# A change to a kernel

A Trainium2 kernel in raw Bass. Each change is traced through the code before it is run; then its result is given, and at the end why.

## The inputs

From the reference program:

~~~python
D_MODEL = 1024
BATCH = 1
SEQ = 256
DEPTH = 1
DEC_BATCH = 1
DEC_SEQ = 1024
PAST_LEN = 512
GRID_W = 64
HEAD_DIM = 64
ATTN_SCALE = HEAD_DIM ** -0.5
EPS = 1e-6
NA_HEADS = 8
NA_WIDTH = NA_HEADS * HEAD_DIM
NA_KH = 8
NA_KW = 16
NA_QCB = 16
NA_KCB = 32
NA_NCB = GRID_W // NA_QCB
WA_Q_HEADS = 8
WA_KV_HEADS = 2
WA_GROUP = WA_Q_HEADS // WA_KV_HEADS
WA_WIDTH = WA_Q_HEADS * HEAD_DIM
WA_KV_WIDTH = WA_KV_HEADS * HEAD_DIM
WINDOW = 128
WA_BLOCK = 128
ROPE_HALF = HEAD_DIM // 2
ROPE_BASE = 10000.0
IN_SPLITS = (NA_WIDTH, NA_WIDTH, NA_WIDTH, NA_WIDTH,
             WA_WIDTH, WA_KV_WIDTH, WA_KV_WIDTH, WA_WIDTH,
             D_MODEL, D_MODEL)
D_IN = 4 * NA_WIDTH + 2 * WA_WIDTH + 2 * WA_KV_WIDTH + 2 * D_MODEL
kernel_name = "hybrid_natten_swa_diffusion_step"
_drawn_inputs = setup_inputs
def setup_inputs(seed: int = 0) -> dict:
    key = jax.random.key(seed)
    ks = jax.random.split(key, 20)
    f32 = jnp.float32
    nrm = lambda k, shp, s: jax.random.normal(k, shp, f32) * s
    return {
        "x_prompt": nrm(ks[0], (BATCH, SEQ, D_MODEL), 1.0),
        "x_sample": nrm(ks[1], (DEC_BATCH, DEC_SEQ, D_MODEL), 1.0),
        "cache_a_k": nrm(ks[2], (DEC_BATCH, DEPTH, PAST_LEN, NA_HEADS, HEAD_DIM), 1.0),
        "cache_a_v": nrm(ks[3], (DEC_BATCH, DEPTH, PAST_LEN, NA_HEADS, HEAD_DIM), 1.0),
        "cache_b_k": nrm(ks[4], (DEC_BATCH, DEPTH, PAST_LEN, WA_KV_HEADS, HEAD_DIM), 1.0),
        "cache_b_v": nrm(ks[5], (DEC_BATCH, DEPTH, PAST_LEN, WA_KV_HEADS, HEAD_DIM), 1.0),
        "c": nrm(ks[6], (DEC_BATCH, D_MODEL), 1.0),
        "c_ctx": nrm(ks[7], (D_MODEL,), 1.0),
        "w_ada": nrm(ks[8], (DEPTH, D_MODEL, 3 * D_MODEL), D_MODEL ** -0.5),
        "b_ada": nrm(ks[9], (DEPTH, 3 * D_MODEL), 0.02),
        "w_in": nrm(ks[10], (DEPTH, D_MODEL, D_IN), D_MODEL ** -0.5),
        "rpb_a": nrm(ks[11], (DEPTH, NA_HEADS, 2 * NA_KH - 1, 2 * NA_KW - 1), 0.1),
        "sink_b": nrm(ks[12], (DEPTH, WA_Q_HEADS), 0.5),
        "w_br_a": nrm(ks[13], (DEPTH, NA_WIDTH, D_MODEL), NA_WIDTH ** -0.5),
        "w_br_b": nrm(ks[14], (DEPTH, WA_WIDTH, D_MODEL), WA_WIDTH ** -0.5),
        "w_out": nrm(ks[15], (DEPTH, D_MODEL, D_MODEL), D_MODEL ** -0.5),
        "final_norm_g": 1.0 + nrm(ks[16], (D_MODEL,), 0.02),
    }
def setup_inputs(seed=0):
    import zlib
    import numpy as np
    out = dict(_drawn_inputs(seed))
    spreads = {}
    factors = {'cache_a_k': 3.364,
     'cache_a_v': 3.015,
     'cache_b_k': 3.808,
     'cache_b_v': 3.406,
     'rpb_a': 64.0,
     'sink_b': 28.856,
     'final_norm_g': 8.197}
    for name, (base, spread) in spreads.items():
        noise = np.random.default_rng([zlib.crc32(name.encode()), seed]).standard_normal(out[name].shape)
        drawn = base * np.exp(spread * noise) if base else spread * noise
        out[name] = __import__('jax').numpy.asarray(drawn.astype(out[name].dtype))
    for name, factor in factors.items():
        out[name] = (out[name] * factor).astype(out[name].dtype)
    return out
~~~

## The kernel

This version passes the check below. Parts that the changes do not touch are left out, as marked.

~~~python
from contextlib import ExitStack
import numpy as np
import concourse.bass as bass
from concourse import mybir
F32 = mybir.dt.float32
F32R = mybir.dt.float32r
ALU = mybir.AluOpType
ACT = mybir.ActivationFunctionType
AX = mybir.AxisListType
P = 128
D = 1024
KD = D // P
# ... lines 13 to 17 left out
ROWS = LAT // GRID_W
NA_HEADS, NA_KH, NA_KW = 8, 8, 16
# ... lines 20 to 27 left out
PAIRS = 4
# ... lines 29 to 35 left out
GPP = 3
UNITS = [(0, 0, 512), (0, 512, 384), (0, 896, 384), (1, 0, 384), (1, 384, 384), (1, 768, 512),
         (2, 0, 384), (2, 384, 384), (2, 768, 256), (2, 1024, 256)]
NU = len(UNITS)
ENDS = [3, 6, 10]
STEPS = 9
# ... lines 42 to 44 left out
CHUNKS_ALL = PAIRS * (NCHUNK["a"] + NCHUNK["b"])
# ... lines 46 to 50 left out
def front(nc, io, block, left, right, right_later, ident, scol, hm, wv, wkb, wt, wraw, craw, w_in, w_hi, w_lo):
    def sem(name):
        return nc.alloc_semaphore(name=name)
# ... lines 54 to 78 left out
    ENDS = [7, 6]
    small_in, ident_in, const_set, table_in = (sem(n) for n in ("small_in", "ident_in", "const_set", "table_in"))
    x_in = [sem(f"x_in{g}") for g in range(3)]
    ring_in = [sem(f"ring_in{i}") for i in range(RING)]
    silu_done, scl_done, mod_hi, mod_lo, ada_used, mod_mm, mod_row, mod_col, mod_ready = (
        sem(n) for n in ("silu_done", "scl_done", "mod_hi", "mod_lo", "ada_used", "mod_mm", "mod_row", "mod_col", "mod_ready"))
    sq_done, rms_done, rstd_done, xn_done, xt_done = (
        sem(n) for n in ("sq_done", "rms_done", "rstd_done", "xn_done", "xt_done"))
    h_done, hi_done, lo_done, wv_hi, wv_lo, wk_hi, wk_lo = (
        sem(n) for n in ("h_done", "hi_done", "lo_done", "wv_hi", "wv_lo", "wk_hi", "wk_lo"))
    k_mm, k_raw, k_swp, k_cos, k_sin, k_rot, k_hi, k_lo, k_copy = (
        sem(n) for n in ("k_mm", "k_raw", "k_swp", "k_cos", "k_sin", "k_rot", "k_hi", "k_lo", "k_copy"))
    mm_done, v_hi, v_lo, v_copy, out_done = (sem(n) for n in ("v_mm", "v_hi", "v_lo", "v_copy", "out_done"))
    v_out = [sem(f"v_out{i}") for i in range(4)]
    wg_in = [sem(f"wg_in{i}") for i in range(2)]
    g_acc, g_mm, g_row = (sem(n) for n in ("g_acc", "g_mm", "g_row"))
# ... lines 95 to 107 left out
    def mod_part(j, part):
        return hm[:, part, j, 0:D]
# ... lines 110 to 115 left out
    def wgate(kg):
        return (gw, craw)[kg % 2]
# ... lines 118 to 120 left out
    def _(sp):
# ... lines 122 to 125 left out
        def load_ada(half, k):
# ... lines 127 to 129 left out
            sp.dma_start(ring(n), io["w_ada"][k * P:(k + 1) * P, half * D:(half + 1) * D]).then_inc(ring_in[n % RING], 16)
# ... lines 131 to 139 left out
        def load_gate(kg):
            if kg >= 2:
                sp.wait_ge(g_acc, 2 * (kg - 1))
            sp.dma_start(wgate(kg)[:, :], io["w_ada"][kg * P:(kg + 1) * P, 2 * D:3 * D]).then_inc(wg_in[kg % 2], 16)
        def load_tile(n):
            src = (io["w_gate"][0], io["w_q"][0], io["w_ka"][0])[n]
            if n > 0:
                sp.wait_ge(w_lo, n)
            sp.dma_start(wraw[:, :], src).then_inc(w_in, 16)
# ... lines 149 to 337 left out
    def _(act):
# ... lines 339 to 345 left out
        def root(g):
            t0, n = XG[g]
            act.wait_ge(sq_done, t0 + n)
            act.activation(rms[:, t0:t0 + n], ss[:, t0:t0 + n], ACT.Sqrt, bias=epsc[:, 0:1], scale=1.0 / D
# ... lines 350 to 372 left out
        def value(u):
# ... lines 374 to 381 left out
            if u in TILE_AT:
                i = TILE_AT.index(u)
                act.wait_ge(w_in, 16 * (i + 1))
                if i == 2:
                    act.wait_ge(g_mm, 1)
                act.activation(wt[:, TILE_SLOT[i], 0, :], wraw[:, :], ACT.Copy, scale=KEY_SCALE if i == 2 else 1.0
# ... lines 388 to 441 left out
    def _(dve):
# ... lines 443 to 488 left out
        def value(u):
# ... lines 490 to 492 left out
            if u in TILE_AT:
                i = TILE_AT.index(u)
                dve.wait_ge(w_hi, i + 1)
                dve.scalar_tensor_tensor(out=wt[:, TILE_SLOT[i], 1, :], in0=wraw[:, :],
# ... lines 497 to 582 left out
def pairs(nc, io, block, hm, ident, wt, wraw, craw, w_in, w_hi, w_lo, tiles, own, counts, earlier_stage, branch, f=None):
    A = branch == "a"
    def sem(name):
        return nc.alloc_semaphore(name=f"{name}_{branch}")
    q1, q2, kk, kc, pr, pt, ost, otmp = (tiles[n] for n in ("q1", "q2", "kk", "kc", "pr", "pt", "ost", "otmp"))
    gst = craw[:, :].rearrange("p (u c) -> p u c", u=2)
# ... lines 589 to 598 left out
    PROJ = 2 if A else 1
    TILES = PROJ + GPP
    SLOT = [0, 1, 2, 0, 1] if A else [0, 2, 1, 2]
    BEFORE = 3 if A else 3 + 5 * PAIRS
# ... lines 603 to 609 left out
    NG = PROJ * 3
# ... lines 611 to 622 left out
    (craw_in, c_split, ckh, cvh, s_done, m_done, exp_done, r_done, p_done, t_done, hi_done, lo_done, pva_done,
     pvb_done, ot_done, o_done, d_done, g_done) = (counts[n] for n in COUNTS)
    g_out = [counts["g_out0"], counts["g_out1"]]
    proj_done, xa, xd, x_used = sem("proj_done"), sem("xa"), sem("xd"), sem("x_used")
    vw_in, m1_done, o_out = sem("vw_in"), sem("m1_done"), sem("o_out")
    if A:
        comb_in = [sem("comb_in0"), sem("comb_in1")]
        ko_done, ko_out, q2_zero = (sem(n) for n in ("ko_done", "ko_out", "q2_zero"))
        stored, v_lo = earlier_stage
    else:
        const_in, band_in, kk_in, m3_done, esk_done, den_done = (
            sem(n) for n in ("const_in", "band_in", "kk_in", "m3_done", "esk_done", "den_done"))
        r_raw, r_swp, r_cos, r_sin, r_rot, nsk_done = (
            sem(n) for n in ("r_raw", "r_swp", "r_cos", "r_sin", "r_rot", "nsk_done"))
        o_out_a, ko_out_a = earlier_stage
    sink_in = counts["sink_in"]
    base = 0 if A else PAIRS
# ... lines 640 to 643 left out
    def chunk_base(p):
        return (0 if A else PAIRS * NCHUNK["a"]) + p * NCHUNK[branch]
# ... lines 646 to 685 left out
    def turns(eng, body):
        for p in range(PAIRS):
            body(p, not A and p == PAIRS - 1)
    def fresh(p):
        return A or p % 2 == 0
    def loads(p):
        return p if A else PAIRS + p // 2
    @block.sync
    def _(sp):
        if A:
            sp.dma_start(sink[:, :], io["sink"].to_broadcast([P, 8])).then_inc(sink_in, 16)
        else:
            sp.wait_ge(m_done, 2 * STEPS * PAIRS)
            sp.dma_start(cos[:, :], io["cos"]).then_inc(const_in, 16)
            sp.dma_start(sin[:, :], io["sin"]).then_inc(const_in, 16)
        def body(p, last):
            pb = p + base
            def load_tile(n):
                i, ahead, _ = SPLITS[n]
                q = p + ahead
                if last and ahead:
                    src = io["w_br"][n // 2]
                elif i >= PROJ:
                    src = io["w_gate"][(q + base) * GPP + (i - PROJ)]
                elif i == 1:
                    src = io["w_ka"][q]
                else:
                    src = io["w_q"][q + base]
                sp.wait_ge(w_lo, p * TILES + BEFORE + n)
                sp.dma_start(wraw[:, :], src).then_inc(w_in, 16)
            def load_caches():
                for slot in range(2):
                    sp.wait_ge(g_out[slot], pb * (NU // 2) * 16)
                sp.dma_start(craw[:, 0:PAST], io["ck" + branch][p]).then_inc(craw_in, 16)
                sp.dma_start(craw[:, PAST:PAST + 4 * CH * HD], io["cv" + branch][p]).then_inc(craw_in, 16)
# ... lines 721 to 751 left out
            if last:
                sp.wait_ge(x_used, p * NG + NG)
                sp.wait_ge(o_out_a, PAIRS * 16)
                sp.wait_ge(o_out, p * 32)
# ... lines 756 to 773 left out
    def _(pe):
        def body(p, last):
# ... lines 776 to 842 left out
            def weighted(s, half):
# ... lines 844 to 847 left out
                if half == 0:
                    pe.wait_ge(o_done, pb * STEPS + s)
# ... lines 850 to 897 left out
    def _(act):
# ... lines 899 to 903 left out
        def body(p, last):
            pb = p + base
            def split_keys():
                act.wait_ge(craw_in, (loads(p) + 1) * 32)
                for h in range(2):
                    r0 = HD * h
                    act.activation(kc[r0:r0 + HD, h, :], craw[r0:r0 + HD, 0:PAST], ACT.Copy,
                                   scale=QSCALE if A else 1.0).then_inc(ckh, 1)
            def split_values():
                act.activation(vc[:, :, :, 0:HD],
                               craw[:, PAST:PAST + 4 * CH * HD].rearrange("p (b h c) -> p b h c", h=CH, c=HD),
# ... lines 915 to 982 left out
            def gate(u):
# ... lines 984 to 989 left out
            def tile_high(n):
                i = SPLITS[n][0] if not (last and n == 3) else 2
                act.wait_ge(w_in, (p * TILES + BEFORE + n + 1) * 16)
                if A:
                    sem, value = [(proj_done, p * NG + 3), (proj_done, p * NG + 6), (d_done, pb * NU + ENDS[0]),
                                  (d_done, pb * NU + ENDS[1]), (d_done, pb * NU + ENDS[2])][n]
                else:
                    sem, value = [(d_done, pb * NU), (proj_done, p * NG + 3), (d_done, pb * NU + ENDS[0]),
                                  (d_done, pb * NU + ENDS[1 if last else 2])][n]
                act.wait_ge(sem, value)
                act.activation(wt[:, SLOT[i], 0, :], wraw[:, :], ACT.Copy, scale=KEY_SCALE if A and i == 1 else 1.0
# ... lines 1001 to 1005 left out
            def low_half(s):
# ... lines 1007 to 1010 left out
                act.wait_ge(o_done, pb * STEPS + s)
# ... lines 1012 to 1028 left out
            for s in range(STEPS + 1):
                if s == STEPS:
                    gate(s)
# ... lines 1032 to 1037 left out
                if s < STEPS:
                    gate(s)
# ... lines 1040 to 1046 left out
                if last and s == 5:
                    act.wait_ge(o_done, pb * STEPS + 3)
                    act.dma_start(io["o_d"][pb, :, 0:2 * P], ost[:, 0:2 * P]).then_inc(o_out, 16)
# ... lines 1050 to 1056 left out
            if not A:
                act.wait_ge(o_done, pb * STEPS + STEPS - 1)
                t0 = 2 * P if last else 0
                act.dma_start(io["o_d"][pb, :, t0:LAT - P], ost[:, t0:LAT - P]).then_inc(o_out, 16)
# ... lines 1061 to 1065 left out
            act.wait_ge(o_done, (pb + 1) * STEPS)
            t0 = 0 if A else LAT - P
            act.dma_start(io["o_d"][pb, :, t0:TOK], ost[:, t0:TOK]).then_inc(o_out, 16)
        turns(act, body)
    @block.vector
    def _(dve):
# ... lines 1072 to 1078 left out
        def body(p, last):
# ... lines 1080 to 1082 left out
            def split_keys():
                for h in range(2):
                    r0, r1 = HD * h, HD * (1 - h)
                    dve.wait_ge(ckh, loads(p) * 2 + h + 1)
                    dve.scalar_tensor_tensor(out=kc[r1:r1 + HD, h, :], in0=craw[r0:r0 + HD, 0:PAST],
                                             scalar=QSCALE if A else 1.0, in1=kc[r0:r0 + HD, h, :].bitcast(F32),
                                             op0=ALU.mult, op1=ALU.subtract).then_inc(c_split, 1)
            def split_values():
                dve.wait_ge(cvh, loads(p) + 1)
                dve.tensor_tensor(vc[:, :, :, HD:],
                                  craw[:, PAST:PAST + 4 * CH * HD].rearrange("p (b h c) -> p b h c", h=CH, c=HD),
# ... lines 1094 to 1226 left out
            def tile_low(n):
                i = SPLITS[n][0] if not (last and n == 3) else 2
                dve.wait_ge(w_hi, p * TILES + BEFORE + n + 1)
                if A and i == 1:
                    dve.scalar_tensor_tensor(out=wt[:, SLOT[i], 1, :], in0=wraw[:, :], scalar=KEY_SCALE,
                                             in1=wt[:, SLOT[i], 0, :].bitcast(F32), op0=ALU.mult, op1=ALU.subtract
                                             ).then_inc(w_lo, 1)
                else:
                    dve.tensor_tensor(wt[:, SLOT[i], 1, :], wraw[:, :], wt[:, SLOT[i], 0, :].bitcast(F32), ALU.subtract
                                      ).then_inc(w_lo, 1)
            def tile_lows(s):
                for n, (_, _, at) in enumerate(SPLITS):
                    if (LAST_AT if last and n == 3 else at) == s:
                        tile_low(n)
            def add_halves(s):
                dve.wait_ge(ot_done, pb * STEPS + s + 1)
                if s == 0:
                    if not A:
                        dve.wait_ge(o_out_a, PAIRS * 16)
                    dve.wait_ge(o_out, p * (O_STORES * 16))
                if s == 0:
                    for h in range(2):
                        c = slice(2 * h * P, 2 * (h + 1) * P)
                        last = dve.tensor_tensor(ost[HD * h:HD * h + HD, LAT:TOK], o_ps[0:HD, c], otmp[0:HD, c], ALU.add)
                    last.then_inc(o_done, 1)
                elif A:
                    h, j = (s - 1) // 4, (s - 1) % 4
                    dst = grid(ost[HD * h:HD * h + HD, :], 0, ROWS, 2 * CW * j, 2 * CW).rearrange("p r (t c) -> p t r c", t=2)
                    dve.tensor_tensor(dst, o_ps[0:HD, 0:2 * P].rearrange("p (t r c) -> p t r c", t=2, c=CW),
                                      otmp[0:HD, 0:2 * P].rearrange("p (t r c) -> p t r c", t=2, c=CW), ALU.add
                                      ).then_inc(o_done, 1)
                else:
                    for t in range(2):
                        last = dve.tensor_tensor(ost[HD * t:HD * t + HD, (s - 1) * P:s * P],
                                                 o_ps[0:HD, t * P:(t + 1) * P], otmp[0:HD, t * P:(t + 1) * P], ALU.add)
                    last.then_inc(o_done, 1)
            for n in range(NG):
                if n == 1 and fresh(p):
                    split_keys()
                if n == 1 and A:
                    split_values()
                if n == PROMPT_AT:
                    prompt_minima()
                projected(n)
                if n == PROMPT_AT:
                    normalise(0)
            if not A and fresh(p):
                split_values()
            for s in range(STEPS + 1):
                if 0 < s < STEPS:
                    minima(s)
                if 2 <= s < STEPS:
                    add_halves(s - 2)
                if s > 0:
                    low(s - 1, range(min(2, chunks[s - 1])))
                if s == STEPS:
                    add_halves(s - 2)
                if 0 < s < STEPS:
                    normalise(s)
                if s > 0:
                    low(s - 1, range(2, chunks[s - 1]))
                if s < STEPS:
                    tile_lows(s)
                if last and 3 <= s < 6:
                    first_gated(dve, f, s - 3)
            if last:
                first_gated(dve, f, 3)
            add_halves(STEPS - 1)
            if last:
                tile_low_f(dve, f, 2)
            if not last:
                tile_lows(STEPS)
        turns(dve, body)
    return o_out, (ko_out if A else x_used)
# ... lines 1301 to 1317 stand in the diff
    dve.tensor_tensor(weight(f, m, 1), weight_raw(f, m), weight(f, m, 0).bitcast(F32), ALU.subtract
                      ).then_inc(f["w_lo"], 1)
def load_first(sp, f, io, n):
    for which, d in enumerate(("gates_d", "o_d")):
        sp.dma_start(f["oz0"][:, n, which, :, :], io[d][2 * n:2 * n + 2, :, 0:CT].rearrange("b p t -> p b t")
                     ).then_inc(f["first_in"][n], 16)
def first_silu(act, f, n):
    act.wait_ge(f["first_in"][n], 32)
    act.activation(f["oz0"][:, n, 0, :, :], f["oz0"][:, n, 0, :, :], ACT.Silu).then_inc(f["silu_done"], 1)
def first_gated(dve, f, n):
    oz0, og = f["oz0"], f["og"]
    dve.wait_ge(f["silu_done"], n + 1)
    dve.tensor_tensor(oz0[:, n, 1, :, :], oz0[:, n, 1, :, :], oz0[:, n, 0, :, :], ALU.mult).then_inc(f["og_prod"], 1)
    dve.wait_ge(f["og_prod"], n + 1)
    dve.tensor_copy(og[:, n, 0, :, :], oz0[:, n, 1, :, :]).then_inc(f["og_hi"], 1)
    dve.wait_ge(f["og_hi"], n + 1)
    dve.tensor_tensor(og[:, n, 1, :, :], oz0[:, n, 1, :, :], og[:, n, 0, :, :].bitcast(F32), ALU.subtract
                      ).then_inc(f["og_lo"], 1)
def finish_tables(nc, own):
# ... lines 1337 to 1343 stand in the diff
    return f
def finish(nc, io, block, f, counts, w_lo, o_out_a, ko_out, o_out, x_used):
    def sem(name):
        return nc.alloc_semaphore(name=f"{name}_f")
    og, oz, oz0, gt, tp, mg, x, y, gate, gain = (
        f[n] for n in ("og", "oz", "oz0", "gt", "tp", "mg", "x", "y", "gate", "gain"))
    ss, rms, rstd, epsc = (f[n] for n in ("ss", "rms", "rstd", "epsc"))
    b_ps, y_ps, wb, wo = f["b_ps"], f["y_ps"], f["wb"], f["wo"]
    w_in = f["w_in"]
    silu_done, og_prod, og_hi, og_lo = f["silu_done"], f["og_prod"], f["og_hi"], f["og_lo"]
    s_done, m_done, exp_done, c_split, lo_done, o_done, g_done, pvb_done = (
        counts[n] for n in ("s_done", "m_done", "exp_done", "c_split", "lo_done", "o_done", "g_done", "pvb_done"))
    g_out = [counts["g_out0"], counts["g_out1"]]
    oz_in = f["first_in"][0:2]
    gt_in = [sem(f"gt_in{s}") for s in range(GSLOTS)]
# ... lines 1359 to 1370 stand in the diff
    tail_sum = rms[:, 0:1]
    tail_junk = oz[:, 0, 0, :, :].rearrange("p a b -> p (a b)")
    t_sum, t_gain, t_out = sem("t_sum"), sem("t_gain"), sem("t_out")
    def turns(eng, body):
        body(0, True, False)
        with eng.Fori(1, CHUNKS_ - 1) as i:
            body(i, False, False)
        body(CHUNKS_ - 1, False, True)
# ... lines 1379 to 1388 stand in the diff
            if not (isinstance(i, int) and i == 1 and n < 2):
                sp.wait_ge(og_lo, i * PIECES + n - 1)
            for which in range(2):
                sp.dma_start(oz[:, n % 2, which, :, :], srcs[which]).then_inc(oz_in[n % 2], 16)
        def load_gt(i, j):
            src = io["gates_d"][8:24, :, bass.ds(i * CT, CT)].rearrange("(w j) p t -> j p w t", w=2)[j]
            if not (isinstance(i, int) and i == 0 and j < GSLOTS):
                sp.wait_ge(b_prod, i * 2 * KD + 2 * (j - GSLOTS + 1))
            sp.dma_start(gt[(j + 2) % GSLOTS][:, :, :], src).then_inc(gt_in[j % GSLOTS], 16)
# ... lines 1398 to 1407 stand in the diff
        load_gt(0, 0)
# ... lines 1409 to 1429 stand in the diff
            for e in range(2):
                src = io["x"][bass.ds(i * CT + e * P, P), :]
                if first:
                    wait_split(sp, f, WT - 2 + e)
                else:
# ... lines 1435 to 1441 stand in the diff
                load_oz(i + 1, 2)
                load_oz(i + 1, 3)
                for j in range(GSLOTS):
                    load_gt(i + 1, j)
            for e in range(2):
                dst = io["y"][bass.ds(i * CT + e * P, P), :]
                sp.wait_ge(y_done, i * 2 + e + 1)
                if last and e == 1:
                    sp.dma_start(dst[:, 0:512], y[:, e, 0:512]).then_inc(y_out[e], 16)
                else:
                    sp.dma_start(dst, y[:, e, :]).then_inc(y_out[e], 16)
        turns(sp, body)
        sp.wait_ge(ko_out, PAIRS * 16)
        sp.wait_ge(y_out[0], CHUNKS_ * 16)
        sp.wait_ge(y_out[1], (CHUNKS_ + 1) * 16)
    @block.scalar
    def _(act):
        def silu(i, n):
            act.wait_ge(oz_in[n % 2], ((i - 1) * (PIECES // 2) + n // 2 + 2) * 32)
            act.activation(oz[:, n % 2, 1, :, :], oz[:, n % 2, 1, :, :], ACT.Silu).then_inc(silu_done, 1)
        def sigmoid(i, j):
            g = gt[(j + 2) % GSLOTS]
            act.wait_ge(gt_in[j % GSLOTS], (i * (KD // GSLOTS) + j // GSLOTS + 1) * 16)
            act.activation(g[:, :, :], g[:, :, :], ACT.Sigmoid).then_inc(sig_done, 1)
        def root(i, e):
            act.wait_ge(res, i * 4 + 2 * e + 2)
            act.activation(x[:, e, :], y[:, e, :], ACT.Square, accum_out=ss[:, e:e + 1]).then_inc(sq_done, 1)
            act.wait_ge(sq_done, i * 2 + e + 1)
            act.activation(rms[:, e:e + 1], ss[:, e:e + 1], ACT.Sqrt, bias=epsc[:, 0:1], scale=1.0 / D
                           ).then_inc(rms_done, 1)
        act.wait_ge(eps_set, 1)
        def body(i, first, last):
            sigmoid(i, 0)
            sigmoid(i, 1)
            if not first:
                for e in range(2):
                    root(i - 1, e)
            for j in range(KD):
                if 0 < j < KD - 1:
                    sigmoid(i, j + 1)
                if first:
                    for m in EXTRA[j]:
                        tile_high_f(act, f, m)
                act.wait_ge(summed, i * KD + j + 1)
                act.activation(mg[:, 0, j, :], tp[:, j % 2, 0, :], ACT.Copy).then_inc(mg_hi, 1)
            if not last:
                for n in range(PIECES):
                    silu(i + 1, n)
            if last:
                root(i, 0)
                for q, cols in enumerate(TAIL):
                    act.wait_ge(res, i * 4 + 2 + q + 1)
                    if q > 0:
                        act.wait_ge(sq_done, i * 2 + q + 1)
                    act.activation(tail_junk[:, 0:cols.stop - cols.start], y[:, 1, cols], ACT.Square, accum_out=tail_ss[q]
                                   ).then_inc(sq_done, 1)
                act.wait_ge(t_sum, 3)
                act.wait_ge(sq_done, i * 2 + 4)
                act.activation(rms[:, 1:2], tail_ss[2], ACT.Sqrt, bias=tail_sum, scale=1.0 / D).then_inc(rms_done, 1)
                act.wait_ge(t_gain, 3)
                act.wait_ge(r_done, i * 2 + 2)
                act.activation(y[:, 1, 512:], x[:, 1, 512:], ACT.Copy, scale=rstd[:, 1:2]).then_inc(t_out, 1)
                act.wait_ge(t_out, 1)
                act.dma_start(io["y"][i * CT + P:i * CT + 2 * P, 512:], y[:, 1, 512:]).then_inc(y_out[1], 16)
        turns(act, body)
    @block.gpsimd
    def _(pool):
# ... lines 1509 to 1512 left out
        pool.memset(epsc[:, 0:1], EPS).then_inc(eps_set, 1)
        def body(i, first, last):
# ... lines 1515 to 1526 left out
    def _(pe):
        pe.wait_ge(exp_done, ALL * 2 * STEPS)
        def body(i, first, last):
            def branch(j, br):
                if first and br == 0:
# ... lines 1532 to 1536 left out
                if not (first and j < 2):
                    pe.wait_ge(b_prod, 2 * (i * KD + j - 2) + br + 1)
                split_mm(pe, b_ps[:, j % 2, br, 0:CT],
                         lambda a, k: wb[j][:, a, (4 * br + k) * P:(4 * br + k + 1) * P],
                         lambda b, k: og[:, 2 * br + k // 2, b, k % 2, :], 4).then_inc(b_done[br], 1)
            for j0 in range(0, KD, 2):
                if first and j0 == 0:
# ... lines 1544 to 1550 left out
            if first:
                pe.wait_ge(lo_done, CHUNKS_ALL)
                pe.wait_ge(o_done, ALL * STEPS)
                pe.wait_ge(g_done, ALL * NU)
            def output(e, n, k, cols=None, out=None):
                cols = cols or slice(n * 512, (n + 1) * 512)
                for q, (a, b) in enumerate(((0, 0), (0, 1), (1, 0))):
                    mm = pe.matmul(out or y_ps[:, e, cols], mg[:, a, k, e * P:(e + 1) * P], wo[k][:, b, cols],
# ... lines 1559 to 1561 left out
            for e in range(2):
                if first:
# ... lines 1564 to 1570 left out
                    pe.wait_ge(gated, i * 4 + 2 * e + n - 3)
                    if last and e == 1 and n == 1:
                        pe.wait_ge(gated, i * 4 + 1)
                        for q in (1, 2):
                            for k in range(KD):
                                output(e, n, k, TAIL[q], tail_ps[q])
                        continue
                    for k in range(KD):
                        if e == 0 and n == 0:
                            pe.wait_ge(mg_lo, i * KD + k + 1)
                        output(e, n, k)
        turns(pe, body)
    @block.vector
    def _(dve):
        def gate_o(i, n):
            dve.wait_ge(silu_done, i * PIECES + n + 1)
            dve.tensor_tensor(oz[:, n % 2, 0, :, :], oz[:, n % 2, 0, :, :], oz[:, n % 2, 1, :, :], ALU.mult
                              ).then_inc(og_prod, 1)
            dve.wait_ge(og_prod, i * PIECES + n + 1)
            if n == 0:
                dve.wait_ge(b_done[1], i * KD)
            dve.tensor_copy(og[:, n, 0, :, :], oz[:, n % 2, 0, :, :]).then_inc(og_hi, 1)
        def scaled(i, e):
            dve.wait_ge(rms_done, i * 2 + e + 1)
            dve.reciprocal(rstd[:, e:e + 1], rms[:, e:e + 1]).then_inc(r_done, 1)
            dve.wait_ge(r_done, i * 2 + e + 1)
            dve.scalar_tensor_tensor(out=y[:, e, :], in0=y[:, e, :], scalar=rstd[:, e:e + 1], in1=gain[:, :],
                                     op0=ALU.mult, op1=ALU.mult).then_inc(y_done, 1)
        def tail(i):
            for q, cols in enumerate(TAIL):
                dve.wait_ge(y_mm, i * 4 + 2 + q + 1)
                dve.tensor_tensor(y[:, 1, cols], tail_ps[q], gate[:, cols], ALU.mult).then_inc(gated, 1)
                dve.wait_ge(gated, i * 4 + 2 + q + 1)
                dve.tensor_tensor(y[:, 1, cols], y[:, 1, cols], x[:, 1, cols], ALU.add).then_inc(res, 1)
                dve.wait_ge(res, i * 4 + 2 + q + 1)
                dve.tensor_tensor(x[:, 1, cols], y[:, 1, cols], gain[:, cols], ALU.mult).then_inc(t_gain, 1)
                if q == 1:
                    dve.wait_ge(sq_done, i * 2 + 3)
                    dve.tensor_tensor(tail_sum, tail_ss[0], tail_ss[1], ALU.add).then_inc(t_sum, 1)
                    dve.wait_ge(t_sum, 1)
                    dve.tensor_scalar(tail_sum, tail_sum, 1.0 / D, None, ALU.mult).then_inc(t_sum, 1)
                    dve.wait_ge(t_sum, 2)
                    dve.tensor_scalar(tail_sum, tail_sum, EPS, None, ALU.add).then_inc(t_sum, 1)
            dve.wait_ge(rms_done, i * 2 + 2)
            dve.reciprocal(rstd[:, 1:2], rms[:, 1:2]).then_inc(r_done, 1)
            dve.wait_ge(r_done, i * 2 + 2)
            dve.wait_ge(t_gain, 3)
            dve.tensor_scalar(y[:, 1, 0:512], x[:, 1, 0:512], rstd[:, 1:2], None, ALU.mult).then_inc(y_done, 1)
        tile_low_f(dve, f, 3)
        def body(i, first, last):
            for j in range(KD):
                dve.wait_ge(sig_done, i * KD + j + 1)
                if not (first and j < 2):
                    dve.wait_ge(mg_lo, i * KD + j - 1)
                for br in range(2):
                    dve.wait_ge(b_done[br], i * KD + j + 1)
                    dve.tensor_tensor(tp[:, j % 2, br, :], b_ps[:, j % 2, br, 0:CT], gt[(j + 2) % GSLOTS][:, br, :], ALU.mult
                                      ).then_inc(b_prod, 1)
                if j == 1 and not first:
                    for e in range(2):
                        scaled(i - 1, e)
                if first:
                    for m in EXTRA[j]:
                        tile_low_f(dve, f, m)
            if not last:
# ... lines 1636 to 1643 stand in the diff
                    dve.wait_ge(y_out[e], i * 16)
                if last and e == 1:
                    tail(i)
                    continue
                for n in range(2):
                    half = slice(n * 512, (n + 1) * 512)
                    dve.wait_ge(y_mm, i * 4 + 2 * e + n + 1)
                    dve.tensor_tensor(y[:, e, half], y_ps[:, e, half], gate[:, half], ALU.mult).then_inc(gated, 1)
                    dve.wait_ge(gated, i * 4 + 2 * e + n + 1)
                    dve.tensor_tensor(y[:, e, half], y[:, e, half], x[:, e, half], ALU.add).then_inc(res, 1)
                if last:
                    scaled(i, e)
        turns(dve, body)
COUNTS = ("craw_in", "c_split", "ckh", "cvh", "s_done", "m_done", "exp_done", "r_done", "p_done", "t_done",
          "hi_done", "lo_done", "pva_done", "pvb_done", "ot_done", "o_done", "d_done", "g_done")
TILES_TOTAL = 3 + 5 * PAIRS + 4 * PAIRS
GAP0, GAP1, GAP2 = 896, 512, 344
def build(nc, io):
    w_in, w_hi, w_lo = (nc.alloc_semaphore(name=n) for n in ("w_in", "w_hi", "w_lo"))
    def sb(stack, name, shape, dt=F32, side="left"):
        return stack.enter_context(nc.sbuf_tensor(name, shape, dt, side=side))
    def ps(stack, name, shape):
        return stack.enter_context(nc.psum_tensor(name, shape, F32))
    with ExitStack() as ctx:
        hm = sb(ctx, "h", [P, 2, KD, TOK], F32R)
        ident = sb(ctx, "ident_sb", [P, P])
        with ExitStack() as first:
            small = {n: sb(first, n, shape, side="right") for n, shape in (
                ("ccol", [P, KD, 2]), ("scol", [P, KD, 4]), ("bcol", [P, 2 * KD]), ("modf", [P, 2 * KD, 2]),
                ("ss", [P, 12]), ("rms", [P, 12]), ("rstd", [P, 12]), ("epsc", [P, 1]), ("pick", [P, 4]))}
            small["scl"] = sb(first, "scl", [P, KD, 4], F32R, "right")
            small["junk"] = sb(first, "junk", [P, D], mybir.dt.bfloat16, "right")
            wv = sb(first, "wv", [P, 2, KD, VH * HD], F32R, "right")
            wkb = sb(first, "wkb", [P, 2, D], F32R, "right")
            with ExitStack() as begin:
                left = dict(small, x1=sb(begin, "x1", [P, 4, D]), x2=sb(begin, "x2", [P, 2, D]),
                            h32=sb(begin, "h32", [P, 2, 512]))
                right = dict(wada=sb(begin, "wada", [P, 6, D], side="right"), x0=sb(begin, "x0", [P, 4, D], side="right"))
            wt = sb(ctx, "wt", [P, 3, 2, D], F32R)
            wraw = sb(ctx, "wraw", [P, D])
            craw = sb(ctx, "craw", [P, D])
            later = {n: sb(first, n, shape, dt, "right") for n, shape, dt in (
                ("cos", [P, LAT], F32), ("sin", [P, LAT], F32), ("raw", [P, 512], F32), ("swp", [P, 512], F32),
                ("rot", [P, 512], F32), ("kst", [P, 2, TOK], F32R), ("vst", [P, 4, VH // 2, 2 * HD], F32R),
                ("vout", [P, 2, VH * HD], F32), ("kout", [P, PROMPT], F32), ("gw", [P, D], F32))}
            for n, shape in (("mod_ps", [P, 512]), ("t_ps", [P, 2, 512]), ("k_ps", [P, 512])):
                later[n] = ps(first, n, shape)
            later["v_ps"] = ps(first, "v_ps", [P, 4, 512])
        tiles = {n: sb(ctx, n, shape, dt) for n, shape, dt in (
            ("q1", [P, 2, TOK], F32R), ("q2", [P, 2, TOK], F32R), ("kk", [P, 2, TOK], F32R), ("kc", [P, 2, PAST], F32R),
            ("ost", [P, TOK], F32), ("otmp", [P, 4 * P], F32), ("mn", [P, 4], F32),
            ("nm", [P, 4], F32), ("mx", [P, 4], F32), ("den", [P, 4], F32), ("rden", [P, 4], F32), ("sink", [P, 8], F32),
            ("nsink", [P, 8], F32), ("nsk", [P, 2], F32), ("esk", [P, 4], F32), ("den2", [P, 4], F32),
            ("norm_f", [P, 8], F32),
            ("pr", [P, 2, NB + PAST + NB], F32), ("pt", [P, 2, 14 * P], F32R))}
        psum = ExitStack()
        for n, shape in (("s_ps", [P, 4, 512]), ("t_ps", [P, 2, 512]), ("o_ps", [P, 512]), ("d_ps", [P, 512])):
            tiles[n] = ps(psum, f"{n}_pairs", shape)
        psum.close()
        with ExitStack() as region:
            own_a = {n: sb(region, n + "_a", shape, dt) for n, shape, dt in (
                ("vw", [P, CB, 4 * HD], F32R), ("vc", [P, PAST // P, 2, 2 * HD], F32R), ("vp", [P, 2, 4 * HD], F32R),
                ("comb", [P, 2, NB + 2 * EDGE], F32))}
        with ExitStack() as region:
            own_b = {n: sb(region, n + "_b", shape, dt) for n, shape, dt in (
                ("vw", [P, 8, 2 * HD], F32R), ("vc", [P, PAST // P, 1, 2 * HD], F32R), ("vp", [P, 2, 2 * HD], F32R),
                ("band", [P, NB], F32), ("gap0", [P, GAP0], F32), ("raw", [P, 512], F32), ("swp", [P, 512], F32),
                ("rot", [P, 512], F32), ("gap1", [P, GAP1], F32), ("cos", [P, LAT], F32), ("sin", [P, LAT], F32))}
    with ExitStack() as ctx:
        wb = [wt[:, 0, :, :], wt[:, 1, :, :]] + [sb(ctx, f"wb{j}", [P, 2, D], F32R) for j in range(2, KD)]
        wo = [sb(ctx, f"wo{k}", [P, 2, D], F32R) for k in range(4)]
        sb(ctx, "kept", [P, P + 4 * D])
        wo.append(sb(ctx, "wo4", [P, 2, D], F32R))
        own_f = {"y": sb(ctx, "y_f", [P, 2, D])}
        wo += [sb(ctx, f"wo{k}", [P, 2, D], F32R) for k in range(5, KD)]
        own_f.update({n: sb(ctx, n + "_f", shape) for n, shape in (
            ("x", [P, 2, D]), ("gate", [P, D]), ("gain", [P, D]), ("kept", [P, GAP2]))})
        own_f["mg"] = sb(ctx, "mg", [P, 2, KD, CT], F32R)
        own_f["tp"] = sb(ctx, "tp", [P, 2, 2, CT])
        own_f["oz"] = sb(ctx, "oz", [P, 2, 2, 2, CT])
        own_f["gt"] = [sb(ctx, f"gt{n}", [P, 2, CT]) for n in range(GSLOTS)]
        with ExitStack() as early:
            own_f["oz0"] = sb(early, "oz0", [P, PIECES, 2, 2, CT])
        own_f["og"] = sb(ctx, "og", [P, PIECES, 2, 2, CT], F32R)
# ... lines 1728 to 1734 stand in the diff
    with nc.Block() as block:
        stored, v_lo = front(nc, io, block, left, right, later, ident, small["scol"], hm, wv, wkb, wt, wraw, craw,
                             w_in, w_hi, w_lo)
        o_out_a, ko_out = pairs(nc, io, block, hm, ident, wt, wraw, craw, w_in, w_hi, w_lo, tiles, own_a, counts,
                                (stored, v_lo), "a")
        o_out, x_used = pairs(nc, io, block, hm, ident, wt, wraw, craw, w_in, w_hi, w_lo, tiles, own_b, counts,
                              (o_out_a, ko_out), "b", f)
        finish(nc, io, block, f, counts, w_lo, o_out_a, ko_out, o_out, x_used)
def constants():
    c = {"ident": np.eye(P, dtype=np.float32)}
    off = np.arange(NB)[None] - P - np.arange(P)[:, None]
    c["band"] = np.where(np.abs(off) <= WINDOW, 0.0, BIG).astype(np.float32)
    half = HD // 2
    inv = (np.float32(10000.0) ** (-np.arange(0, half, 2, dtype=np.float32) / np.float32(half))).astype(np.float32)
    t = np.arange(LAT)
    pos = np.stack([t // GRID_W, t % GRID_W]).astype(np.float32)
    ang = pos[:, None, :] * inv[None, :, None]
    cos, sin = np.cos(ang).astype(np.float32), np.sin(ang).astype(np.float32)
    c["cos"] = np.tile(np.concatenate([cos, cos], 1).reshape(HD, LAT), (2, 1))
    c["sin"] = np.tile(np.concatenate([-sin, sin], 1).reshape(HD, LAT), (2, 1))
    return c
def neighbourhood():
    r, q = np.arange(P)[:, None] // CW, np.arange(P)[:, None] % CW
    kr, kc = np.arange(P)[None] // CW, np.arange(P)[None] % CW
    first = np.clip(r - NA_KH // 2, 0, ROWS - NA_KH)
    in_rows = (kr >= first) & (kr < first + NA_KH)
    at, inside = [], []
    for blocks, edge in (((-1, 0, 1), False), ((0, 1), True), ((-1, 0), True)):
        for b in blocks:
            dc = CW * b + kc - q
            at.append((np.clip(kr - r, 1 - NA_KH, NA_KH - 1) + NA_KH - 1) * (2 * NA_KW - 1)
                      + np.clip(dc, 1 - NA_KW, NA_KW - 1) + NA_KW - 1)
            inside.append(in_rows & (edge | ((dc >= -NA_KW // 2) & (dc < NA_KW // 2))))
    return np.concatenate(at, 1), np.concatenate(inside, 1)
def layout(x_prompt, x_sample, cache_a_k, cache_a_v, cache_b_k, cache_b_v, c, c_ctx, w_ada, b_ada, w_in, rpb_a,
           sink_b, w_br_a, w_br_b, w_out, final_norm_g):
    f = lambda a: np.asarray(a)
    a = constants()
    a["x"] = np.concatenate([f(x_sample)[0], f(x_prompt)[0]])
    a["c_col"] = np.stack([f(c)[0], f(c_ctx)], -1).reshape(KD, P, 2).transpose(1, 0, 2)
    a["b_col"] = f(b_ada)[0, :2 * D].reshape(2 * KD, P).T
    a["b_gate"] = f(b_ada)[:, 2 * D:]
    a["w_ada"] = f(w_ada)[0]
    blocks = f(w_in)[0].reshape(KD, P, -1, P).transpose(2, 1, 0, 3).reshape(-1, P, D)
    a["w_q"] = np.concatenate([blocks[0:4], blocks[16:20], np.zeros_like(blocks[0:1])])
    a["w_ka"], a["w_kb"] = np.concatenate([blocks[4:8], np.zeros_like(blocks[0:1])]), blocks[20]
    a["w_gate"] = np.concatenate([blocks[12:16], blocks[22:26], blocks[26:42], np.zeros_like(blocks[0:1])])
    cols = f(w_in)[0].reshape(KD, P, -1).transpose(1, 0, 2)
    a["w_v"] = np.concatenate([cols[:, :, 1024:1536], cols[:, :, 2688:2816]], -1)
    a["w_br"] = np.concatenate([f(w)[0].reshape(4, P, KD, P).transpose(2, 1, 0, 3) for w in (w_br_a, w_br_b)], 2
                               ).reshape(KD, P, D)
    a["w_out"] = f(w_out)[0].reshape(KD, P, D).transpose(1, 0, 2)
    a["cka"] = f(cache_a_k)[0, 0].transpose(1, 2, 0).reshape(PAIRS, P, PAST)
    a["cva"] = f(cache_a_v)[0, 0].reshape(4, P, PAIRS, P).transpose(2, 1, 0, 3).reshape(PAIRS, P, 4 * P)
    kb = f(cache_b_k)[0, 0].transpose(1, 2, 0)
    a["ckb"] = np.stack([np.concatenate([kb[p // 2]] * 2) for p in range(PAIRS)])
    vb = f(cache_b_v)[0, 0].reshape(4, P, 2, HD).transpose(2, 1, 0, 3).reshape(2, P, 4 * HD)
    a["cvb"] = np.stack([vb[p // 2] for p in range(PAIRS)])
    at, inside = neighbourhood()
    a["bias"] = np.where(inside, f(rpb_a)[0].reshape(NA_HEADS, -1)[:, at], np.float32(-BIG))
    a["sink"] = f(sink_b)
    a["gain"] = f(final_norm_g)[None]
    return {k: np.ascontiguousarray(v) for k, v in a.items()}
SCRATCH = {"v_d": [TOK, VH * 2 * HD], "kb_d": [2, 2, HD, TOK], "gates_d": [GATE_BLOCKS, P, TOK],
           "o_d": [KD, P, TOK], "gate_d": [2, D]}
OUTS = {"y": [TOK, D], "new_ak": [PAIRS, P, PROMPT], "new_av": [PROMPT, 8 * HD], "new_bk": [P, PROMPT],
# ... lines 1801 to 1820 left out
~~~

## The check

Each version is built for the chip and then run in the instruction-level simulator with its race detector on. The run must end, and the outputs must be finite and agree with the reference within bounds. A version can fail by a data race, a semaphore race, a deadlock, NaN or inf, wrong values, a read of memory that it has not written, or a refusal by the build. The simulator fills memory that was never written with NaN and refuses most reads of bytes that still belong to an earlier tile.

## Change 1, to the kernel above

~~~diff
--- before.py
+++ after.py
@@ -1301,17 +1301,19 @@
 CT = 256
 PIECES = 4
 GSLOTS = 4
+STAGES = 6
+GATE_STAGE, GAIN_STAGE = 2, 3
 CHUNKS_ = TOK // CT
 WT = 2 * KD
 def weight(f, m, part):
     return f["wb"][m][:, part, :] if m < KD else f["wo"][m - KD][:, part, :]
 def weight_raw(f, m):
-    return f["stage"][(m - 2) % 4]
+    return f["stage"][(m - 2) % STAGES]
 def wait_split(eng, f, m):
     if m >= 2:
         eng.wait_ge(f["w_lo"], m - 1)
 def tile_high_f(act, f, m):
-    act.wait_ge(f["w_in"][(m - 2) % 4], ((m - 2) // 4 + 1) * 16)
+    act.wait_ge(f["w_in"][(m - 2) % STAGES], ((m - 2) // STAGES + 1) * 16)
     act.activation(weight(f, m, 0), weight_raw(f, m), ACT.Copy).then_inc(f["w_hi"], 1)
 def tile_low_f(dve, f, m):
     dve.wait_ge(f["w_hi"], m - 1)
@@ -1337,7 +1339,7 @@
     def sem(name):
         return nc.alloc_semaphore(name=f"{name}_f")
     f = dict(own)
-    f["w_in"] = [sem(f"w_in{s}") for s in range(4)]
+    f["w_in"] = [sem(f"w_in{s}") for s in range(STAGES)]
     f["first_in"] = [sem(f"first_in{n}") for n in range(PIECES)]
     for n in ("w_hi", "w_lo", "silu_done", "og_prod", "og_hi", "og_lo"):
         f[n] = sem(n)
@@ -1359,12 +1361,14 @@
     sig_done, b_prod, summed, mg_hi, mg_lo = (sem(n) for n in ("sig", "b_prod", "summed", "mg_hi", "mg_lo"))
     b_done = [sem("b_done0"), sem("b_done1")]
     x_in, y_out = [sem("x_in0"), sem("x_in1")], [sem("y_out0"), sem("y_out1")]
-    gate_in, gain_in, eps_set = sem("gate_in"), sem("gain_in"), sem("eps_set")
+    eps_set = sem("eps_set")
+    gate_in, gain_in = w_in[GATE_STAGE], w_in[GAIN_STAGE]
+    STAGED = 2 * 16
     y_mm, gated, res, sq_done, rms_done, r_done, y_done = (
         sem(n) for n in ("y_mm", "gated", "res", "sq", "rms", "r", "y"))
     ALL = 2 * PAIRS
     HALF = NU // 2
-    EXTRA = [[4], [5], [6], [7, 8], [9], [10, 11], [12, 13], [14, 15]]
+    EXTRA = [[4], [5], [6], [7, 8], [9, 10], [11, 12], [13, 14], [15]]
     TAIL = [slice(0, 512), slice(512, 768), slice(768, 1024)]
     tail_ss = [ss[:, 0:1], ss[:, 1:2], epsc[:, 1:2]]
     tail_ps = [y_ps[:, 1, 0:512], y_ps[:, 1, 512:768], y_ps[:, 0, 0:256]]
@@ -1379,10 +1383,10 @@
     @block.sync
     def _(sp):
         def load_w(m):
-            if m >= 6:
-                wait_split(sp, f, m - 4)
+            if m >= 2 + STAGES:
+                wait_split(sp, f, m - STAGES)
             src = io["w_br"][m] if m < KD else io["w_out"][:, m - KD, :]
-            sp.dma_start(weight_raw(f, m), src).then_inc(w_in[(m - 2) % 4], 16)
+            sp.dma_start(weight_raw(f, m), src).then_inc(w_in[(m - 2) % STAGES], 16)
         def load_oz(i, n):
             tok = bass.ds(i * CT, CT)
             srcs = [io[d][2 * n:2 * n + 2, :, tok].rearrange("b p t -> p b t") for d in ("o_d", "gates_d")]
@@ -1398,10 +1402,10 @@
         sp.wait_ge(o_out, (PAIRS - 1) * 32 + 16)
         load_first(sp, f, io, 3)
         sp.wait_ge(s_done, ALL * STEPS)
-        load_w(2)
-        load_w(3)
+        for m in range(2, 6):
+            load_w(m)
         sp.wait_ge(w_lo, TILES_TOTAL)
-        load_w(4)
+        load_w(6)
         sp.wait_ge(m_done, ALL * 2 * STEPS)
         sp.wait_ge(g_out[0], (ALL - 1) * HALF * 16)
         sp.wait_ge(g_out[1], (ALL - 1) * HALF * 16)
@@ -1409,21 +1413,23 @@
         load_gt(0, 1)
         sp.wait_ge(g_out[0], ALL * HALF * 16)
         sp.wait_ge(g_out[1], ALL * HALF * 16)
-        load_w(5)
+        load_w(7)
         sp.wait_ge(pvb_done, ALL * SAMPLES)
         load_gt(0, 2)
         load_gt(0, 3)
-        load_w(6)
-        sp.wait_ge(o_out, PAIRS * 32 + 16)
+        load_w(8)
         def body(i, first, last):
             for j in range(GSLOTS, KD):
                 if first:
-                    load_w(2 * j - 1)
-                    load_w(2 * j)
+                    load_w(2 * j + 1)
                 load_gt(i, j)
+                if first and j < KD - 1:
+                    load_w(2 * j + 2)
             if first:
-                load_w(WT - 1)
+                wait_split(sp, f, 2 + GAIN_STAGE + STAGES)
                 sp.dma_start(gain[:, :], io["gain"].to_broadcast([P, D])).then_inc(gain_in, 16)
+            if first:
+                sp.wait_ge(o_out, PAIRS * 32 + 16)
             if not last:
                 load_oz(i + 1, 0)
                 load_oz(i + 1, 1)
@@ -1435,7 +1441,9 @@
                     sp.wait_ge(sq_done, i * 2 + e - 1)
                 sp.dma_start(x[:, e, :], src).then_inc(x_in[e], 16)
             stream = io["gate_d"][bass.ds(i // (LAT // CT), 1), :].to_broadcast([P, D])
-            if not first:
+            if first:
+                wait_split(sp, f, 2 + GATE_STAGE + STAGES)
+            else:
                 sp.wait_ge(gated, i * 4)
             sp.dma_start(gate[:, :], stream).then_inc(gate_in, 16)
             if not last:
@@ -1636,8 +1644,8 @@
                 for n in range(PIECES):
                     gate_o(i + 1, n)
             if first:
-                dve.wait_ge(gain_in, 16)
-            dve.wait_ge(gate_in, (i + 1) * 16)
+                dve.wait_ge(gain_in, STAGED + 16)
+            dve.wait_ge(gate_in, STAGED + (i + 1) * 16)
             for e in range(2):
                 dve.wait_ge(x_in[e], (i + 1) * 16)
                 if not first:
@@ -1728,7 +1736,7 @@
         own_f["b_ps"] = ps(ctx, "b_ps", [P, 2, 2, 512])
         own_f["y_ps"] = ps(ctx, "y_ps", [P, 2, D])
         x = own_f["x"]
-        own_f.update(wb=wb, wo=wo, stage=[x[:, 0, :], x[:, 1, :], wraw[:, :], craw[:, :]])
+        own_f.update(wb=wb, wo=wo, stage=[x[:, 0, :], x[:, 1, :], own_f["gate"][:, :], own_f["gain"][:, :], wraw[:, :], craw[:, :]])
         own_f.update({n: tiles["norm_f"][:, 2 * i:2 * i + 2] for i, n in enumerate(("ss", "rms", "rstd", "epsc"))})
     counts = {n: nc.alloc_semaphore(name=n + "_pairs") for n in COUNTS + ("g_out0", "g_out1", "sink_in")}
     f = finish_tables(nc, own_f)
~~~

### Trace

1. Hunks in order.
- Constants: `STAGES = 6`, `GATE_STAGE, GAIN_STAGE = 2, 3`; `weight_raw` and `tile_high_f` go modulo 6.
- `finish_tables`: six `w_in` semaphores instead of four.
- `finish`: `gate_in` and `gain_in` become `w_in[2]` and `w_in[3]`; `STAGED = 32`; `EXTRA` is regrouped.
- `load_w`: the reuse distance becomes 6.
- Sync prologue: tiles 2 to 5 load after `s_done`, then 6, 7, 8; the wait for `o_out >= PAIRS * 32 + 16` leaves the prologue.
- Sync body: weights interleave with `load_gt`; `gain` waits for split 11, `gate` for split 10; the `o_out` wait now follows `gain`.
- Vector: the `gain` and `gate` waits gain `STAGED`.
- Build: `stage` becomes x0, x1, gate, gain, wraw, craw.

2. Stage map from `(m - 2) % STAGES`: slot 0 (x0) holds m = 2, 8, 14; slot 1 (x1) holds 3, 9, 15; slot 2 (gate) 4, 10; slot 3 (gain) 5, 11; slot 4 (wraw) 6, 12; slot 5 (craw) 7, 13. `load_w(8)` waits for `wait_split(2)`, which is `w_lo >= 1`; `load_w(10)` for split 4; `load_w(15)` for split 9. Each is the previous tenant of its slot. The final `x` loads wait for splits 14 and 15, the last tenants of slots 0 and 1. Reuse within the ring closes.

3. Semaphore sharing. `w_in[2]` receives 16 from m=4, 32 from m=10, then 48 from the first `gate` load. `tile_high_f` waits for 16 at m=4 and 32 at m=10. Can the gate load satisfy the 32 early? It is behind `wait_split(sp, f, 10)`, which needs the low half of tile 10, hence its high half, hence the 32 wait already passed. The DVE waits for 32+16 = 48 on trip 0, 64 on trip 1 and 112 on trip 4. Later gate loads are held by `sp.wait_ge(gated, i * 4)`. `w_in[3]` ends at 48 behind split 11 in the same way. `w_in = f["w_in"]` is bound before the alias. No semaphore race here.

4. Deadlock question on the sync order: w9, gt4, w10, w11, gt5, w12, w13, gt6, w14, w15, gt7. w10 needs split 4 (`EXTRA[0]`); w11 split 5 (`EXTRA[1]`); w12 split 6 (`EXTRA[2]`); w13 and w14 splits 7 and 8 (`EXTRA[3]`); w15 split 9 (`EXTRA[4]`). gt4 to gt7 need `b_prod` 2, 4, 6, 8, that is j = 0 to 3. ScalarE takes `sigmoid(i, 7)` at j=6, and w15 and gt7 need only j <= 4 work. `EXTRA[4]` uses 9 and 10, both issued before; `EXTRA[5]` uses 11 and 12; `EXTRA[6]` 13 and 14; `EXTRA[7]` 15. No cycle is seen in the printed lines.

5. The two new staging buffers are written much earlier than before: `load_w(4)` fills `gate` and `load_w(5)` fills `gain`, right after `sp.wait_ge(s_done, ALL * STEPS)`. Formerly both were first written in the body, behind `o_out >= 144`. Question: what else occupies those addresses? The second `with ExitStack() as ctx` starts after the first closed, so the left side restarts at its base. Bytes per partition of the second layout:
- wb2 to wb7: 6 x 8192 = 49152; wo0 to wo3: 32768, total 81920.
- `kept`: (128 + 4096) x 4 = 16896, to 98816; wo4 to 107008; y to 115200; wo5 to wo7 to 139776.
- x 139776 to 147968; gate 147968 to 152064; gain 152064 to 156160; second kept (344 x 4 = 1376) to 157536.

6. First layout, with TOK = 1024 + 256 = 1280 and PAST = 512:
- hm 2 x 8 x 1280 x 4 = 81920; ident 512, to 82432; wt 24576 to 107008; wraw and craw to 115200.
- q1, q2, kk at 10240 each, to 145920; kc 4096 to 150016.
- ost 5120: 150016 to 155136; otmp 2048 to 157184.
- eleven small tensors; at 32 bytes each they take 352, ending at 157536.

The matches at wt slots 0 and 1 (the first kept), at wraw/craw and at 157536, where `norm_f` must survive, support the arithmetic; the ost boundaries do not depend on the padding of the small tensors.

7. Overlap: gate covers the last 2048 bytes of kc and ost columns 0 to 511. Gain covers ost columns 512 to 1279 and the first 256 floats of otmp. For x the old neighbours were kk and kc, operands of the score matmuls, which `s_done` plausibly covers. ost and otmp are not score operands; their users finish later.

8. Who uses ost in the last pair of branch b? DVE `add_halves(s)` writes columns (s-1)*128 to s*128 for s = 1 to 8, and columns 1024 to 1279 at s=0. ScalarE issues three stores: columns 0:256 at s=5; 256:896 after `act.wait_ge(o_done, pb * STEPS + STEPS - 1)`; 896:1280 after `act.wait_ge(o_done, (pb + 1) * STEPS)`. With `o_out` these make 96+16 = 112, 128 and 144.

9. Does the prologue order those before `load_w(4)`? `sp.wait_ge(o_out, (PAIRS - 1) * 32 + 16)` is 3*32+16 = 112, so it covers only the first store, columns 0:256. `s_done >= ALL * STEPS` says the score products of step 8 exist. It does not say that the softmax, transposes, weighted products and additions of that step have happened: `add_halves(STEPS - 1)` is the last addition, after `low(8)`, all downstream of those scores. `first_in[3]` from `load_first` is not waited for by sync there. Nothing printed orders the store of columns 256:896 before the load into gate, whose second half is columns 256:511.

10. Gain is worse. Column 896 onward of ost is still to be written by `add_halves(8)` on the DVE, and the first half of otmp is an operand of that addition, with `low_half` as its apparent writer. `load_w(5)` writes over both with only `s_done` behind it. Both loads come before `sp.wait_ge(w_lo, TILES_TOTAL)`, so even that wait cannot help. The Trainium skill's DMA page says that DMAs issued from different engines interleave on the same 16 DMA engines and that a completion semaphore is the ordering an author has; here the sync load and the ScalarE store share none.

11. The moved wait `sp.wait_ge(o_out, PAIRS * 32 + 16)` = 144 used to be the guard before the first write of gate and gain. Its new place protects `load_oz(i + 1, ...)`, which reads `o_d`, but it comes after the loads of tiles 4, 5, 10 and 11 into these bytes. kc under gate is a score operand and adds nothing worse.

12. Weighing: the ring counts, shared semaphores and sync order close. The unordered writes of gate and gain over live ost and otmp do not, and they are unordered on every schedule because the needed final scores come before the last additions and stores. Corrupted `o_d` values would follow, but the race detector meets the unordered access first. The forecast is a data race between `load_w(4)`/`load_w(5)` and the last pair's ost/otmp accesses.

Verdict before the run: it fails with a data race (chance of passing: 4 in 100).

### Result

The version failed with a data race.

~~~text
RaceCondition: Single-core race (core 0)
WRITE(gain_f) without proper synchronization with prior op WRITE(otmp) which is Activation instruction #946, but this WRITE is only synchronized with Activation instructions through #940. The current op is SDMA packets on HWDGE queue of SP (qSPDynamicHW) engines 0,1,2,3,4,5,6,7,8,9,10,11,12,13,14,15 (#194 on engine 0).
Prior Instruction I-10915 : ACT Activation wait:S[o_done_pairs]>=69 out=[dt.float32@otmp_set:[[512, 64], [1, 256]]] in=[dt.float32@o_ps_pairs_set+32768:[[512, 64], [1, 256]], 0, 1, 0] func=ActivationFunctionType.Copy  update:S[ot_done_pairs]++1
Current Instruction I-12201 :  SP DMACopy out=[dt.float32@gain_f_set:[[1024, 128], [1, 1024]]] in=[dt.float32@in_w_br_set+655360:[[1024, 128], [1, 1024]]] queue=qSPDynamicHW mode=Copy oob_is_err=True cce_op=AluOpType.bypass single_packet=False ant_dge_precooked=True  update:S[w_in3_f]+=16
~~~

## Trying a fix

Steps 7 and 10 found it: queue entry #194 is tile 5, at offset 655360, entering `gain_f` over `otmp`; Activation is ordered through #940, not #946. Both borrowed buffers need `o_out` at 144 first. Stages 4 and 5 suit them: tiles 6 and 7 can wait, while x, `wraw` and `craw` serve earlier.

~~~diff
--- before.py
+++ after.py
@@ -1303,5 +1303,5 @@
 GSLOTS = 4
 STAGES = 6
-GATE_STAGE, GAIN_STAGE = 2, 3
+GATE_STAGE, GAIN_STAGE = 4, 5
 CHUNKS_ = TOK // CT
 WT = 2 * KD
@@ -1403,8 +1403,8 @@
         load_first(sp, f, io, 3)
         sp.wait_ge(s_done, ALL * STEPS)
-        for m in range(2, 6):
-            load_w(m)
+        load_w(2)
+        load_w(3)
         sp.wait_ge(w_lo, TILES_TOTAL)
-        load_w(6)
+        load_w(4)
         sp.wait_ge(m_done, ALL * 2 * STEPS)
         sp.wait_ge(g_out[0], (ALL - 1) * HALF * 16)
@@ -1414,9 +1414,11 @@
         sp.wait_ge(g_out[0], ALL * HALF * 16)
         sp.wait_ge(g_out[1], ALL * HALF * 16)
-        load_w(7)
+        load_w(5)
         sp.wait_ge(pvb_done, ALL * SAMPLES)
         load_gt(0, 2)
         load_gt(0, 3)
-        load_w(8)
+        sp.wait_ge(o_out, PAIRS * 32 + 16)
+        for m in range(6, 9):
+            load_w(m)
         def body(i, first, last):
             for j in range(GSLOTS, KD):
@@ -1429,6 +1431,4 @@
                 wait_split(sp, f, 2 + GAIN_STAGE + STAGES)
                 sp.dma_start(gain[:, :], io["gain"].to_broadcast([P, D])).then_inc(gain_in, 16)
-            if first:
-                sp.wait_ge(o_out, PAIRS * 32 + 16)
             if not last:
                 load_oz(i + 1, 0)
@@ -1737,5 +1737,5 @@
         own_f["y_ps"] = ps(ctx, "y_ps", [P, 2, D])
         x = own_f["x"]
-        own_f.update(wb=wb, wo=wo, stage=[x[:, 0, :], x[:, 1, :], own_f["gate"][:, :], own_f["gain"][:, :], wraw[:, :], craw[:, :]])
+        own_f.update(wb=wb, wo=wo, stage=[x[:, 0, :], x[:, 1, :], wraw[:, :], craw[:, :], own_f["gate"][:, :], own_f["gain"][:, :]])
         own_f.update({n: tiles["norm_f"][:, 2 * i:2 * i + 2] for i, n in enumerate(("ss", "rms", "rstd", "epsc"))})
     counts = {n: nc.alloc_semaphore(name=n + "_pairs") for n in COUNTS + ("g_out0", "g_out1", "sink_in")}
~~~

The wait for 144 orders all `ost` stores, and through `o_done` the last `otmp` reads, before tiles 6 and 7. Tiles 4 and 5 again follow the guards of `wraw` and `craw`. Each aliased semaphore still gets two tile loads, 6 and 12 or 7 and 13, so `STAGED` stays 32. The final loads now wait for splits 12 and 13, which need nothing issued after them. Left-out consumers of the regrouped tiles remain the main risk, a modest one. Chance of passing: 88 in 100.

The patched version passed the check.

The pass confirms that the patched version has no race left that the check sees; it was not run on a chip. The patch cures the fault: the wait for 144 now precedes the first write of gate and gain, and six stages remain. It gives up the early use of both buffers and the deferred `o_out` wait. Putting that wait before `load_w(4)` in the failing version would be another place to mend (not run).

## Why change 1 failed

The rule is that bytes are not reused before the last users of their earlier tensors are ordered; it comes from the message and the printed layout. Before the change, `sp.wait_ge(o_out, PAIRS * 32 + 16)` stood in the prologue, ahead of the first writes of gate and gain. The change made `load_w(4)` and `load_w(5)` write gate and gain ahead of it, so tile 5 entered gain with no order against the late Activation write of `otmp` in the same bytes.

A chip would be exposed too: the Trainium skill's overview calls unsynchronised access to one memory a real hazard. Either `otmp` or the staged weights may be damaged (not run).

The trace in hindsight. Steps 5 to 10 decided it; step 10 names `load_w(5)` against otmp. Two details are false. Step 9, "whose second half is columns 256:511": gate's second half is ost columns 0 to 511, and 256 to 511 are its last quarter. Step 10, "Column 896 onward of ost is still to be written by `add_halves(8)`": it writes 896 to 1023; 1024 to 1279 come from `add_halves(0)`. Neither alters the finding. Step 12's "Corrupted `o_d` values would follow" says more than the code shows: the unordered write may damage them or the staged weights. The "apparent writer" of otmp rested on left-out lines; the message settles that it is an Activation. The score-operand claim for kc in steps 7 and 11 rested on left-out lines. The second race, of `load_w(4)` with the ost store, is not named by the message (not run); the patched version does not have it.

To carry over. When staging moves into a buffer that was first written late, add up which earlier tensors share its bytes, and check that a wait before the new first write follows the last read, write and store of each.
